# A change to a kernel

A Trainium2 kernel in Tile for eight cores. Each change is traced through the code before it is run; then its result is given, and at the end why.

## The inputs

From the reference program:

~~~python
D_MODEL = 1024
BATCH = 1
SEQ = 2048
DEPTH = 1
N_MIXERS = 2
N_LRU = (DEPTH + N_MIXERS - 1) // N_MIXERS
N_SSD = DEPTH // N_MIXERS
CONV_W = 4
EPS = 1e-6
LRU_WIDTH = D_MODEL
LRU_HEADS = 8
LRU_BLOCK = LRU_WIDTH // LRU_HEADS
LRU_C = 8.0
SSD_D_INNER = 2 * D_MODEL
SSD_HEAD_DIM = 64
SSD_HEADS = SSD_D_INNER // SSD_HEAD_DIM
SSD_GROUPS = 4
SSD_HPG = SSD_HEADS // SSD_GROUPS
SSD_STATE = 128
SSD_CHUNK = 128
SSD_CONV_DIM = SSD_D_INNER + 2 * SSD_GROUPS * SSD_STATE
SSD_IN_DIM = SSD_D_INNER + SSD_CONV_DIM + SSD_HEADS
N_EXPERTS = 16
N_EXPERT_GROUPS = 4
EXPERTS_PER_GROUP = N_EXPERTS // N_EXPERT_GROUPS
TOP_K = 2
D_EXPERT = D_MODEL // 4
kernel_name = "hybrid_rglru_ssd_grouped_moe_adaln"
~~~

The reference program's inputs, by name, type and shape, before any split over the cores:

~~~text
x: bfloat16 [1, 2048, 1024]
c: bfloat16 [1, 1024]
ada_w: bfloat16 [1, 1024, 6144]
ada_b: bfloat16 [1, 6144]
norm1_g: bfloat16 [1, 1024]
norm2_g: bfloat16 [1, 1024]
lru_w_in: bfloat16 [1, 1024, 2048]
lru_conv_w: bfloat16 [1, 4, 1024]
lru_conv_b: bfloat16 [1, 1024]
lru_wa: bfloat16 [1, 8, 128, 128]
lru_ba: bfloat16 [1, 1024]
lru_wx: bfloat16 [1, 8, 128, 128]
lru_bx: bfloat16 [1, 1024]
lru_lambda: bfloat16 [1, 1024]
lru_w_out: bfloat16 [1, 1024, 1024]
ssd_w_in: bfloat16 [0, 1024, 5152]
ssd_conv_w: bfloat16 [0, 4, 3072]
ssd_conv_b: bfloat16 [0, 3072]
ssd_dt_bias: bfloat16 [0, 32]
ssd_a_log: bfloat16 [0, 32]
ssd_d: bfloat16 [0, 32]
ssd_norm_g: bfloat16 [0, 2048]
ssd_w_out: bfloat16 [0, 2048, 1024]
router_w: bfloat16 [1024, 16]
router_b: bfloat16 [16]
moe_w_gate: bfloat16 [1, 16, 1024, 256]
moe_w_up: bfloat16 [1, 16, 1024, 256]
moe_w_down: bfloat16 [1, 16, 256, 1024]
final_norm_g: bfloat16 [1024]
~~~

## The kernel

This version passes the check below. Parts that the changes do not touch are left out, as marked.

~~~python
import math
import concourse.bass as bass
from concourse.libnrt import PhysicalAddress, get_dma_mask_from_physical, logical_to_physical_core_id
from concourse import mybir
BF = mybir.dt.bfloat16
F32 = mybir.dt.float32
I32 = mybir.dt.int32
AF = mybir.ActivationFunctionType
OP = mybir.AluOpType
AX = mybir.AxisListType
EIGHT = ("core_a", "core_b", "hbm")
GROUPS = [list(range(8))]
EPS = 1e-6
TILES = (6, 14)
BATCHES = (2, 2, 2, 1, 1, 1, 1)
def input_shard_spec():
    return {
        "lru_conv_w": (None, None, EIGHT),
        "lru_conv_b": (None, EIGHT),
        "lru_wa": (None, EIGHT, None, None),
        "lru_ba": (None, EIGHT),
        "lru_wx": (None, EIGHT, None, None),
        "lru_bx": (None, EIGHT),
        "lru_lambda": (None, EIGHT),
    }
def kernel(tc, ins, outs):
    nc = tc.nc
    out = outs[0]
    pid = nc.partition_id()
    eid = pid // 2
    half = pid % 2
    V, S, G, T = nc.vector, nc.scalar, nc.gpsimd, nc.tensor
    ET = mybir.EngineType
    with (
# ... lines 35 to 38 left out
        tc.tile_pool(name="dr", bufs=1, space=bass.MemoryType.DRAM) as dp,
# ... lines 40 to 43 left out
    ):
        def bank(name):
            return pp.tile([128, 512], F32, name=name, tag="bank")
        def abank(name):
            return ap_.tile([128, 512], F32, name=name, tag="acc")
        def tbank(name):
            return tp.tile([128, 8, 128], BF, name=name, tag="tbank")
        def gate(dst, src):
            V.tensor_copy(dst, src)
# ... lines 53 to 59 left out
        ct = cp.tile([128, 8], BF, name="ct")
        def load_x(h):
            t = bp.tile([128, 1024], BF, name=f"x{h}")
            for s in range(2):
                nc.sync.dma_start(out=t[s * 64 : s * 64 + 64, :], in_=xv[h, s, bass.ds(pid, 1)].rearrange("o i n -> (o i) n"))
            xt.append(t)
        S.preload_act_table_set("natural_log_exp_and_others")
        rowsA = cp.tile([16, 128], BF, name="rowsA")
        rowsB = cp.tile([8, 128], BF, name="rowsB")
        warm = cp.tile([128, 1], F32, name="warm")
        V.memset(warm[:], 0.0)
        ones = cp.tile([128, 128], BF, name="ones")
        V.memset(ones[:], 1.0)
        mhalf = cp.tile([128, 1], F32, name="mhalf")
        V.memset(mhalf[:], -0.5)
        epst = cp.tile([128, 1], F32, name="epst")
        V.memset(epst[:], EPS)
        lnh = cp.tile([128, 1], F32, name="lnh")
        V.memset(lnh[:], math.log(0.5))
        identf = cp.tile([128, 128], F32, name="identf")
        G.memset(identf[:], 1.0)
        G.affine_select(out=identf[:], in_=identf[:], compare_op=OP.is_equal, fill=0.0, base=0, pattern=[[-1, 128]], channel_multiplier=1)
        ident = cp.tile([128, 128], BF, name="ident")
# ... lines 83 to 85 left out
        adabA = cp.tile([1, 256], BF, name="adabA")
# ... lines 87 to 90 left out
        adaA = mp.tile([128, 8, 256], BF, name="adaA", tag="ada")
        nc.sync.dma_start(out=adaA[:], in_=adaw[:, :, bass.ds(pid * 256, 256)])
        load_x(1)
        win = mp.tile([128, 8, 2, 128], BF, name="win", tag="win")
# ... lines 95 to 100 left out
        wax = mp.tile([128, 2, 128], BF, name="wax")
        goff = pid * 256 + 2048 + eid // 2 * 2048
        adab = cp.tile([1, 256], BF, name="adab")
        adabB = cp.tile([1, 256], BF, name="adabB")
        rb = cp.tile([1, 16], BF, name="rb")
        rw = cp.tile([128, 8, 16], BF, name="rw")
        def late_loads():
            nc.sync.dma_start(out=wax[:, 0, :], in_=ins["lru_wa"][0, 0])
            nc.sync.dma_start(out=wax[:, 1, :], in_=ins["lru_wx"][0, 0])
            nc.sync.dma_start(out=adab[:], in_=ins["ada_b"][:, bass.ds(goff, 256)])
            nc.sync.dma_start(out=adabB[:], in_=ins["ada_b"][:, bass.ds(pid * 256 + 3072, 256)])
            nc.sync.dma_start(out=rb[:], in_=ins["router_b"].rearrange("(o e) -> o e", o=1))
            nc.sync.dma_start(out=rw[:], in_=ins["router_w"].rearrange("(k p) e -> p k e", p=128))
        def rstd_from(ss, name):
            ms = sp.tile([128, 1], F32, name=f"ms_{name}", tag="ms")
            V.tensor_scalar(ms[:], ss, 1.0 / 1024, EPS, OP.mult, OP.add)
            r = sp.tile([128, 1], F32, name=f"r_{name}", tag="rstd")
            G.tensor_tensor(r[:], ms[:], mhalf[:], OP.pow)
            return r
        hA = [bp.tile([128, 2, 4096], BF, name=f"hA{h}", tag=f"H{h}") for h in range(2)]
        modA = cp.tile([128, 8, 2], F32, name="modA")
        modB = cp.tile([128, 8, 2], F32, name="modB")
        g12 = cp.tile([128, 2, 1024], BF, name="g12")
        Vall = cp.tile([128, 8, 16], BF, name="Vall")
        yr = [bp.tile([128, 8, 128], BF, name=f"yr{h}") for h in range(2)]
        x1d = dp.tile([2048, 1024], BF, name="x1d")
        meta = cp.tile([128, 16, 10], BF, name="meta")
        def send_in(cc, sems, o, i, **kw):
            r = sems.pop(0)
            inc = cc.remote_dma_broadcast_einops(o, i, remote_sem=r, **kw)
            cc.wait_inc(r, inc, acquire=[o])
        def coll(stream, o, i, **kw):
            send_in(rcc, rsems, o, i, **kw)
        cneg = cp.tile([128, 8], F32, name="cneg")
        cond = cp.tile([128, 8], BF, name="cond")
# ... lines 136 to 139 left out
        def mod_cols(w, brow, name):
            mps = bank(f"modp{name}")
            for n in range(2):
                for k in range(8):
                    T.matmul(mps[:, n : n + 1], lhsT=w[:, k, n * 128 : n * 128 + 128], rhs=cond[:, k : k + 1], start=(k == 0), stop=False)
                T.matmul(mps[:, n : n + 1], lhsT=brow[0:1, n * 128 : n * 128 + 128], rhs=ones[0:1, 0:1], start=False, stop=True)
            own = cp.tile([128, 2], F32, name=f"mod_own{name}")
            V.tensor_copy(own[:], mps[:, 0:2])
            return own
        def normed(h):
            junk = sp.tile([128, 1024], BF, name="junk", tag="junk", bufs=1)
            ss = sp.tile([128, 1], F32, name="ss", tag="ss")
            S.activation(junk[:], xt[h][:], AF.Square, accum_out=ss[:])
            r = rstd_from(ss[:], f"n1{h}")
            xn = sp.tile([128, 1024], BF, name="xn", tag="xn")
            V.tensor_scalar(xn[:], xt[h][:], r[:], None, OP.mult)
            return xn
        hn = []
        with tc.collective(replica_groups=GROUPS, shared_outs=[hA[0][:], hA[1][:], modA[:]], sems=5, stream="a") as cc:
            sems = list(cc.sems)
            def gather_x(h, xn, between=None):
                pt = tbank(f"pt{h}")
                for k in range(8):
                    T.transpose(pt[:, k, :], xn[:, k * 128 : (k + 1) * 128], ident[:])
                own = mp.tile([128, 2, 8, 64], BF, name=f"own{h}")
                for q in range(2):
                    V.tensor_copy(own[:, q], pt[:, :, q * 64 : q * 64 + 64])
                    send_in(cc, sems, hA[h][:, q].rearrange("p (r f) -> p r f", r=8), own[:, q].rearrange("p k t -> p (k t)"), repeat="R p f -> S p R f")
                    if between is not None and q == 0:
                        between()
                    hn.append(hA[h][:, q].rearrange("p (r k t) -> p r k t", r=8, k=8))
            xTt = []
            def flip_x(h):
                pt = pp.tile([128, 8, 128], BF, name=f"xT{h}", tag="bank")
                for k in range(8):
                    T.transpose(pt[:, k, :], xt[h][:, k * 128 : (k + 1) * 128], ident[:])
                t = mp.tile([128, 8, 128], BF, name=f"xTt{h}")
                S.copy(t[:], pt[:])
                xTt.append(t)
            xn0 = normed(0)
            flip_x(0)
            def send_mod():
                mA = mod_cols(adaA, adabA, "A")
                send_in(cc, sems, modA[:], mA[:], repeat="R p f -> S p R f")
# ... lines 184 to 194 left out
        iota = cp.tile([128, 128], I32, name="iota")
        G.iota(iota[:], pattern=[[1, 128]], base=0, channel_multiplier=0)
        pidx = cp.tile([128, 1], I32, name="pidx")
        G.iota(pidx[:], pattern=[[1, 1]], base=0, channel_multiplier=1)
        qi = cp.tile([128, 16], I32, name="qi")
        G.iota(qi[:], pattern=[[1024, 2], [64, 8]], base=0, channel_multiplier=0)
        thi = cp.tile([128, 8, 4, 17], I32, name="thi")
        G.iota(thi[:], pattern=[[0, 8], [0, 4], [128, 17]], base=0, channel_multiplier=0)
        trif = cp.tile([128, 128], F32, name="trif")
        G.memset(trif[:], 1.0)
        G.affine_select(out=trif[:], in_=trif[:], compare_op=OP.is_ge, fill=0.0, base=0, pattern=[[1, 128]], channel_multiplier=-1)
        ltg = cp.tile([128, 4, 4], F32, name="ltg")
        G.memset(ltg[:], 1.0)
        G.affine_select(out=ltg[:], in_=ltg[:], compare_op=OP.is_gt, fill=0.0, base=0, pattern=[[1, 4], [-1, 4]], channel_multiplier=0)
        condr = mp.tile([128, 8, 128], BF, name="condr")
        G.tensor_copy(condr[:], cond[:, :, None].to_broadcast([128, 8, 128]))
        thr = cp.tile([128, 8, 4, 17], F32, name="thr")
        G.tensor_copy(thr[:], thi[:])
        G.affine_select(out=thr[:, 0:4], in_=thr[:, 0:4], compare_op=OP.is_gt, fill=1e9, base=0, pattern=[[1, 4], [-1, 4], [0, 17]], channel_multiplier=0)
        G.affine_select(out=thr[:, 4:8], in_=thr[:, 4:8], compare_op=OP.is_equal, fill=1e9, base=0, pattern=[[1, 4], [-1, 4], [0, 17]], channel_multiplier=0)
# ... lines 215 to 220 left out
        cols = cp.tile([128, 24], F32, name="cols")
# ... lines 222 to 224 left out
        a1 = cp.tile([128, 8], F32, name="a1")
        V.scalar_tensor_tensor(a1[:], shsc[:, 8:16], 1.0, cols[:, 0:8], OP.add, OP.mult)
        b1 = cp.tile([128, 8], BF, name="b1")
        V.tensor_copy(b1[:], shsc[:, 0:8])
        wins = mp.tile([128, 8, 2, 128], BF, name="wins")
        binc = cp.tile([128, 2], F32, name="binc")
        def scaled_in(t):
            for k in range(8):
                V.tensor_scalar(wins[:, k, t], win[:, k, t], a1[:, k : k + 1], None, OP.mult)
            bps = bank("bps")
            for k in range(8):
                T.matmul(bps[:, 0:1], lhsT=win[:, k, t, :], rhs=b1[:, k : k + 1], start=(k == 0), stop=(k == 7))
            V.tensor_copy(binc[:, t : t + 1], bps[:, 0:1])
        scaled_in(1)
        hba = cp.tile([128, 2], F32, name="hba")
        V.tensor_scalar(hba[:], cols[:, 21:23], 0.5, None, OP.mult)
        lam = cols[:, 23:24]
        ab = cp.tile([128, 1], F32, name="ab")
        S.activation(ab[:], lam, AF.Abs)
        ex = cp.tile([128, 1], F32, name="ex")
        S.activation(ex[:], ab[:], AF.Exp, scale=-1.0)
        lnv = cp.tile([128, 1], F32, name="lnv")
        S.activation(lnv[:], ex[:], AF.Ln, bias=1.0)
        mx = cp.tile([128, 1], F32, name="mx")
        V.tensor_scalar(mx[:], lam, -1.0, 0.0, OP.mult, OP.max)
        c1 = cp.tile([128, 1], F32, name="c1")
        V.tensor_scalar(c1[:], lnv[:], mx[:], -4.0, OP.add, OP.mult)
        c1b = cp.tile([128, 1], F32, name="c1b")
        V.tensor_scalar(c1b[:], c1[:], -2.0**-22, None, OP.add)
        diag = mp.tile([128, 4, 128], BF, name="diag")
        for k in range(4):
            V.tensor_scalar(diag[:, k, :], ident[:], cols[:, 16 + k : 17 + k], None, OP.mult)
        xbr = mp.tile([128, 3 + 2048], BF, name="xbr")
        V.memset(xbr[:, 0:3], 0.0)
        yT = [mp.tile([128, 8, 2, 64], BF, name=f"yT{h}") for h in range(2)]
# ... lines 260 to 262 left out
        def inproj(s, t):
            if t:
                p = tp.tile([128, 512], F32, name="px", tag="tbank")
            else:
                p = pgs[s] = bank("pg")
            for k in range(8):
                T.matmul(p[:], lhsT=wins[:, k, t, :], rhs=hn[s][:, :, k, :], start=(k == 0), stop=(k == 7))
            if t:
                pxs[s] = p
        def pre(s):
            c0 = 3 + s * 512
            V.tensor_scalar(xbr[:, c0 : c0 + 512], pxs[s][:], binc[:, 1:2], None, OP.add)
        def gelu(s):
            gel[s] = mp.tile([128, 512], BF, name="gel", bufs=4)
            S.activation(gel[s][:], pgs[s][:], AF.Gelu_apprx_tanh, bias=binc[:, 0:1])
        def conv(s):
            c0 = s * 512
            pc = bank("pc")
            for k in range(4):
                T.matmul(pc[:], lhsT=diag[:, k, :], rhs=xbr[:, c0 + k : c0 + k + 512], start=(k == 0), stop=(k == 3))
            pcs[s] = pc
        def biased(s):
            pc = pcs[s]
            xbs[s] = mp.tile([128, 512], BF, name="xb", bufs=2)
            V.tensor_scalar(xbs[s][:], pc[:], cols[:, 20:21], None, OP.add)
        def gates(s):
            pr, pi = abank("pr"), abank("pi")
            T.matmul(pr[:], lhsT=wax[:, 0, :], rhs=xbs[s][:], start=True, stop=True)
            T.matmul(pi[:], lhsT=wax[:, 1, :], rhs=xbs[s][:], start=True, stop=True)
            prs[s] = (pr, pi)
        def tanhs(s):
            pr, pi = prs[s]
            trs[s] = mp.tile([128, 512], F32, name="tr", bufs=2)
            ti = mp.tile([128, 512], BF, name="ti", bufs=2)
            S.activation(trs[s][:], pr[:], AF.Tanh, scale=0.5, bias=hba[:, 0:1])
            S.activation(ti[:], pi[:], AF.Tanh, scale=0.5, bias=hba[:, 1:2])
            tis[s] = ti
        def gated(s):
            ti = tis[s]
            ixs[s] = mp.tile([128, 512], BF, name="ix", bufs=2)
            V.scalar_tensor_tensor(ixs[s][:], ti[:], 1.0, xbs[s][:], OP.add, OP.mult)
        def decay(s):
            avs[s] = mp.tile([128, 512], F32, name="av", bufs=2)
            S.activation(avs[s][:], trs[s][:], AF.Exp, scale=c1[:], bias=c1b[:])
        def squared(s):
            ws[s] = mp.tile([128, 512], F32, name="w", bufs=2)
            V.scalar_tensor_tensor(ws[s][:], avs[s][:], 1.0 - 2.0**-23, avs[s][:], OP.min, OP.mult)
        def sqrt(s):
            S.activation(ws[s][:], ws[s][:], AF.Ln, scale=-1.0, bias=1.0)
            sqs[s] = mp.tile([128, 512], BF, name="sq", bufs=2)
            S.activation(sqs[s][:], ws[s][:], AF.Exp, scale=0.5, bias=lnh[:])
        hss = {}
        def bv(s):
            b = mp.tile([128, 512], BF, name="bv", bufs=2)
            V.tensor_tensor(b[:], ixs[s][:], sqs[s][:], OP.mult)
            return b
        def scan(s, b):
            hss[s] = mp.tile([128, 512], BF, name="hs", bufs=2)
            V.tensor_tensor_scan(hss[s][:], avs[s][:], b[:], 0.0 if s == 0 else hss[s - 1][:, 511:512], OP.mult, OP.add)
        def out_gate(s):
            V.tensor_tensor(yT[s // 2][:, :, s % 2, :], hss[s][:].rearrange("p (r t) -> p r t", r=8), gel[s][:].rearrange("p (r t) -> p r t", r=8), OP.mult)
        def recur(s):
            scan(s, bv(s))
            out_gate(s)
        def exchange(h):
            coll("y", yr[h][:], yT[h][:].rearrange("p r s t -> p r (s t)"), rearrange="R p S f -> S p R f")
        def table(name):
            S.preload_act_table_set(name)
        LNEXP, GELU, SILU = "natural_log_exp_and_others", "gelu_apprx_tanh_and_others", "silu_and_others"
# ... lines 332 to 334 left out
        adaG = mp.tile([128, 8, 256], BF, name="adaG", tag="ada")
        adaB = mp.tile([128, 8, 256], BF, name="adaB", tag="win")
        wown = mp.tile([128, 1024], BF, name="wown")
        wov = ins["lru_w_out"][0].rearrange("(k p) n -> p k n", p=128)
        wout = wp.tile([128, 8, 1024], BF, name="wout", tag="W")
        wgu = wp.tile([128, 4, 8, 512], BF, name="wgu")
        wd = wp.tile([128, 4, 2, 1024], BF, name="wd")
        fgs = {n: cp.tile([64 * n, 512], BF, name=f"fg{n}") for n in (1, 2)}
        def load_out(q, src):
            gate(wout[0:1, q * 4, 0:1], src)
            nc.sync.dma_start(out=wout[:, q * 4 : q * 4 + 4], in_=wov[:, q * 4 : q * 4 + 4])
        def load_down(g, src):
            gate(wd[0:1, g, 0, 0:1], src)
            nc.sync.dma_start(out=wd[:, g], in_=ins["moe_w_down"][0, bass.ds(eid + 4 * g, 1)].rearrange("o (k p) d -> p (o k) d", p=128))
        def load_up(g, n, src):
            gate(wgu[0:1, g, 0, n * 256 : n * 256 + 1], src)
            nc.sync.dma_start(out=wgu[:, g, :, n * 256 : n * 256 + 256], in_=ins[("moe_w_gate", "moe_w_up")[n]][0, bass.ds(eid + 4 * g, 1)].rearrange("o (k p) f -> p (o k) f", p=128))
        def fold_g2(g, k, e=V):
            e.tensor_tensor(wd[:, g, k], wd[:, g, k], g12[:, 1, :], OP.mult)
# ... lines 354 to 379 left out
        iotaf = cp.tile([128, 128], F32, name="iotaf")
        V.tensor_copy(iotaf[:], iota[:])
        iotab = cp.tile([128, 128], BF, name="iotab")
        V.tensor_copy(iotab[:], iota[:])
        tri = cp.tile([128, 128], BF, name="tri")
        V.tensor_copy(tri[:], trif[:])
        lt = cp.tile([128, 4, 4, 4], F32, name="lt")
        V.tensor_copy(lt[:], ltg[:, None, :, :].to_broadcast([128, 4, 4, 4]))
        tki_ = cp.tile([128, 2], I32, name="tki_")
        V.tensor_single_scalar(tki_[:, 0:1], pidx[:], 63, OP.bitwise_and)
        V.tensor_single_scalar(tki_[:, 1:2], pidx[:], 6, OP.logical_shift_right)
        tkf = cp.tile([128, 2], F32, name="tkf")
        V.tensor_copy(tkf[:], tki_[:])
        V.tensor_scalar(tkf[:, 1:2], tkf[:, 1:2], 512.0, None, OP.mult)
        tokB = cp.tile([128, 16], F32, name="tokB")
        V.tensor_copy(tokB[:], qi[:])
        V.tensor_scalar(tokB[:], tokB[:], tkf[:, 1:2], None, OP.add)
        p31i = cp.tile([128, 1], I32, name="p31i")
        V.tensor_single_scalar(p31i[:], pidx[:], 31, OP.bitwise_and)
        p31 = cp.tile([128, 1], F32, name="p31")
        V.tensor_copy(p31[:], p31i[:])
        selz = cp.tile([128, 224], BF, name="selz")
        V.memset(selz[:], 0.0)
        V.tensor_scalar(selz[:, 96:128], iotaf[:, 0:32], p31[:], None, OP.is_equal)
        rst0 = cp.tile([128, 4, 16], F32, name="rst0")
        V.memset(rst0[:], 1.0)
        V.memset(rst0[:, :, 0:1], 0.0)
        rst1 = cp.tile([128, 4, 8], F32, name="rst1")
        V.tensor_copy(rst1[:], rst0[:, :, 0:8])
        trim = cp.tile([128, 128], BF, name="trim")
# ... lines 410 to 421 left out
        g12o = cp.tile([128, 256], BF, name="g12o")
# ... lines 423 to 439 left out
        wt = pp.tile([128, 8, 128], BF, name="wt", tag="bank")
# ... lines 441 to 452 left out
        woT = mp.tile([128, 8, 128], BF, name="woT")
# ... lines 454 to 458 left out
        a2 = cp.tile([128, 8], F32, name="a2")
        V.scalar_tensor_tensor(a2[:], shsc2[:, 8:16], 1.0, cols[:, 8:16], OP.add, OP.mult)
        b2 = cp.tile([128, 8], F32, name="b2")
        V.tensor_copy(b2[:], shsc2[:, 0:8])
        def halves(f, hl):
            V.tensor_copy(hl[:, :, 0, :], f[:])
            V.tensor_tensor(hl[:, :, 1, :], f[:], hl[:, :, 0, :], OP.subtract)
        rwf = cp.tile([128, 8, 16], F32, name="rwf")
        V.tensor_tensor(rwf[:], rw[:], a2[:, :, None].to_broadcast([128, 8, 16]), OP.mult)
        rwbf = mp.tile([128, 8, 16], F32, name="rwbf")
# ... lines 469 to 472 left out
        rwg = cp.tile([128, 8, 16], BF, name="rwg")
        V.tensor_tensor(rwg[:], rwf[:], g1p[:, 0:8, None].to_broadcast([128, 8, 16]), OP.mult)
        gated(3)
        rwh = cp.tile([128, 8, 2, 16], BF, name="rwh")
        halves(rwf, rwh)
        rwb = mp.tile([128, 8, 2, 16], BF, name="rwb")
# ... lines 479 to 485 left out
        vown = cp.tile([128, 16], BF, name="vown")
# ... lines 487 to 500 left out
        lb = cp.tile([128, 16], F32, name="lb")
        V.tensor_reduce(lb[:], lbp[:, 0:272].rearrange("p (k e) -> p e k", e=16), AX.X, OP.add)
        for h in range(2):
            t = cp.tile([128, 16], F32, name=f"xl{h}")
# ... lines 505 to 511 left out
        def residual(h, n):
            if n == 0:
                x1bs[h] = bp.tile([128, 1024], BF, name=f"x1b{h}")
                ss2s[h] = sp.tile([128, 2], F32, name="ss2")
# ... lines 516 to 524 left out
        def add_residual(h, n):
            x1b, po = x1bs[h], pos_[h, n]
            c = slice(n * 512, n * 512 + 512)
            t1 = sp.tile([128, 512], F32, name="t1")
            V.tensor_tensor(t1[:], po[:], g12[:, 0, c], OP.mult)
            V.tensor_tensor(x1b[:, c], t1[:], xt[h][:, c], OP.add)
        def squares(h, n):
            c = slice(n * 512, n * 512 + 512)
            junk = sp.tile([128, 1024], BF, name="junk", tag="junk", bufs=1)
            S.activation(junk[:, c], x1bs[h][:, c], AF.Square, accum_out=ss2s[h][:, n : n + 1])
        def send_rows(h, q):
            coll("r", x1d[h * 1024 + q * 512 : h * 1024 + q * 512 + 512].rearrange("(r i) n -> r i n", r=8), x1bs[h][q * 64 : q * 64 + 64], repeat="R i n -> S R i n")
        mts = {}
        def route(h, fill=()):
            fill = list(fill)
            lp, ss2 = lps[h], ss2s[h]
            ss = sp.tile([128, 1], F32, name="ss", tag="ss")
            V.tensor_reduce(ss[:], ss2[:], AX.X, OP.add)
            r = sp.tile([128, 1], F32, name=f"r_n2{h}", tag="rstd")
            S.activation(r[:], ss[:], AF.Ln, scale=1.0 / 1024, bias=epst[:])
            S.activation(r[:], r[:], AF.Exp, scale=-0.5)
            lg = sp.tile([128, 16], F32, name="lg")
# ... lines 547 to 552 left out
            nm = sp.tile([128, 1], F32, name="nm")
            V.tensor_reduce(nm[:], lg[:], AX.X, OP.max, negate=True)
            e = sp.tile([128, 4, 4], F32, name="e")
# ... lines 556 to 560 left out
            gt = sp.tile(shp, F32, name="gt4")
            ge = sp.tile(shp, F32, name="ge4")
# ... lines 563 to 565 left out
            mt = mts[h] = sp.tile([128, 10], BF, name="mt")
# ... lines 567 to 573 left out
            rk = sp.tile([128, 4, 4], F32, name="rk4")
            V.tensor_reduce(rk[:], gt[:], AX.X, OP.add)
            yield
            top = sp.tile([128, 4, 4], F32, name="top")
            V.scalar_tensor_tensor(top[:], rk[:], 1.5, e[:], OP.is_lt, OP.mult)
            yield
            gs = sp.tile([128, 4], F32, name="gs")
            V.tensor_reduce(gs[:], top[:], AX.X, OP.add)
            yield
            gm = sp.tile([128, 1], F32, name="gm")
            V.tensor_reduce(gm[:], gs[:], AX.X, OP.max)
            yield
            eq = sp.tile([128, 4], F32, name="eq")
# ... lines 587 to 589 left out
            cum = sp.tile([128, 4], F32, name="cum")
            V.tensor_tensor_scan(cum[:], ones[:, 0:4], eq[:], 0.0, OP.mult, OP.add)
            yield
            ohf = sp.tile([128, 4], F32, name="ohf")
# ... lines 594 to 598 left out
            g4 = sp.tile([128, 4], F32, name="g4")
# ... lines 600 to 604 left out
        def run(*gens):
            todo = [[g, 0] for g in gens]
            while todo:
                for it in list(todo):
                    if it[1]:
                        it[1] -= 1
                        continue
                    r = next(it[0], "end")
                    if r == "end":
                        todo.remove(it)
                    elif isinstance(r, int):
                        it[1] = r
        def chain(*gens):
            for g in gens:
                yield from g
        def folds(*gk):
            for g, k in gk:
                yield 4
                fold_g2(g, k)
# ... lines 624 to 641 left out
        def second_half():
            scan(3, bv3)
            yield
            out_gate(3)
            exchange(1)
            send_rows(0, 0)
            yield
# ... lines 649 to 653 left out
        for _ in range(9):
            wp_ = bank("wp_")
            T.matmul(wp_[:], lhsT=ident[:], rhs=hss[2][:], start=True, stop=True)
        for n in range(2):
            residual(1, n)
        add_residual(1, 0)
        squares(1, 0)
        for n, t in fgs.items():
            gate(t[0:1, 0:1], x1bs[1][0:1, 0:1])
            gate(t[32 * n : 32 * n + 1, 0:1], x1bs[1][32 * n : 32 * n + 1, 0:1])
            for m in range(2):
                nc.sync.dma_start(out=t[32 * n * m : 32 * n * m + 32 * n, :], in_=ins["final_norm_g"][m * 512 : m * 512 + 512].rearrange("(o n) -> o n", o=1).to_broadcast([32 * n, 512]))
        def rest_of_second():
            yield 3
            add_residual(1, 1)
            squares(1, 1)
            yield 5
            yield from route(1)
        mx_pool.__exit__(None, None, None)
        with tc.sbuf_pool(name="moe", bufs=1) as kp:
            rA = bp.tile([128, 8, 1024], BF, name="rA", tag="H0")
            rB = kp.tile([128, 2, 1024], BF, name="rB")
            recv = [rA[:, j] for j in range(8)] + [rB[:, j] for j in range(2)]
            ogA = bp.tile([128, 8, 1024], BF, name="ogA", tag="H1")
            ogB = wp.tile([128, 8, 1024], BF, name="ogB", tag="W")
            ogC = kp.tile([128, 4, 1024], BF, name="ogC")
            ogs = [ogA[:, 0:4], ogA[:, 4:8], ogB[:, 0:4], ogB[:, 4:6], ogB[:, 6:8], ogC[:, 0:2], ogC[:, 2:4]]
            left = cp.tile([128, 16, 4], BF, name="left")
            def sort(ps):
                NT, Q = TILES[ps], (8, 16)[ps]
                NJ = NT // 2
                m = meta[:, 0:Q]
                oh = (m[:, :, 0:4] if ps == 0 else left[:]).rearrange("p q g -> p g q")
                cps = bank("cps")
                W = 4 * Q
                tot = cps[:, 0:W].rearrange("p (g q) -> p g q", g=4)
                cmt = cps[:, W : 2 * W].rearrange("p (g q) -> p g q", g=4)
                yield "cps"
                T.matmul(tot, lhsT=ones[:], rhs=oh, start=True, stop=True)
                T.matmul(cmt, lhsT=trim[:], rhs=oh, start=True, stop=True)
                inc = kp.tile([128, 4, Q], F32, name=f"inc{ps}")
                V.tensor_tensor_scan(inc[:].rearrange("p g q -> p (g q)"), (rst1, rst0)[ps][:].rearrange("p g q -> p (g q)"), cps[:, 0:W], 0.0, OP.mult, OP.add)
                yield
                R, I0, I1 = ((8, 1, 9), (4, 0, 16))[ps]
                cmp = kp.tile([128, R, 4, I1 - I0], F32, name=f"cmp{ps}")
                V.tensor_tensor(cmp[:], inc[:, None, :, Q - 1 : Q].to_broadcast([128, R, 4, I1 - I0]), thr[:, 0:R, :, I0:I1], (OP.is_ge, OP.is_gt)[ps])
                yield
                base = kp.tile([128, R], F32, name=f"base{ps}")
                V.tensor_reduce(base[:], cmp[:].rearrange("p r g i -> p r (g i)"), AX.X, OP.add)
                yield
                rank_ = kp.tile([128, 4, Q], F32, name=f"rank{ps}")
                V.tensor_tensor(rank_[:], cmt, inc[:], OP.add)
                yield
                pm = kp.tile([128, 4, Q], F32, name=f"pm{ps}")
                V.scalar_tensor_tensor(pm[:], base[:, 0:4, None].to_broadcast([128, 4, Q]), 128.0, rank_[:], OP.mult, OP.add)
                yield
                if ps == 0:
                    lim = kp.tile([128, 4], F32, name="lim")
                    lim2 = kp.tile([128, 4], F32, name="lim2")
                    V.tensor_scalar(lim[:], base[:, 0:4], -128.0, 128.0 * NT, OP.mult, OP.add)
                    yield
                    V.scalar_tensor_tensor(lim2[:], base[:, 4:8], 128.0, lim[:], OP.mult, OP.min)
                    ok = kp.tile([128, 4, Q], F32, name="ok")
# ... lines 717 to 721 left out
                    yield
                else:
                    V.tensor_tensor(pm[:], pm[:], oh, OP.mult)
                    yield
                pos = kp.tile([128, Q], F32, name=f"pos{ps}")
                V.tensor_reduce(pos[:], pm[:].rearrange("p g q -> p q g"), AX.X, OP.add)
                yield
                posi = kp.tile([128, Q], I32, name=f"posi{ps}")
                V.tensor_scalar(posi[:], pos[:], -1.0, None, OP.add)
                yield
                hl = kp.tile([128, 2, Q], I32, name=f"hl{ps}")
# ... lines 733 to 736 left out
                hlb = kp.tile([128, 2, Q], BF, name=f"hlb{ps}")
                V.tensor_copy(hlb[:], hl[:])
                yield
                ahot = kp.tile([128, Q, NT], BF, name=f"ahot{ps}")
                V.tensor_tensor(ahot[:], iotab[:, None, 0:NT].to_broadcast([128, Q, NT]), hlb[:, 0, :, None].to_broadcast([128, Q, NT]), OP.is_equal)
                yield
                val = kp.tile([128, Q, 6], BF, name=f"val{ps}")
                G.tensor_copy(val[:, :, 0:1], m[:, :, bass.ds(4 + eid, 1)])
                G.tensor_copy(val[:, :, 1], tkf[:, 0:1].to_broadcast([128, Q]))
                G.tensor_copy(val[:, :, 2], tokB[:, 0:Q])
                G.tensor_copy(val[:, :, 3:5], m[:, :, 8:10])
                G.memset(val[:, :, 5:6], -4096.0)
                rr = kp.tile([128, Q, NT, 6], BF, name=f"rr{ps}")
                G.tensor_tensor(rr[:], ahot[:, :, :, None].to_broadcast([128, Q, NT, 6]), val[:, :, None, :].to_broadcast([128, Q, NT, 6]), OP.mult)
                bhot = kp.tile([128, Q, 128], BF, name=f"bhot{ps}")
                for q in range(0, Q, 8):
# ... lines 753 to 756 left out
                for q in range(Q):
                    T.matmul(srt[:, 0 : NT * 6], lhsT=bhot[:, q, :], rhs=rr[:, q].rearrange("p t v -> p (t v)"), start=(q == 0), stop=(q == Q - 1))
                sv = kp.tile([128, NT, 6], F32, name=f"sv{ps}")
                V.tensor_copy(sv[:].rearrange("p t v -> p (t v)"), srt[:, 0 : NT * 6])
                yield
                me = kp.tile([128, NJ, 6], F32, name=f"me{ps}")
                V.tensor_copy(me[:], sv[:].rearrange("p (j h) v -> p h j v", h=2)[:, bass.ds(half, 1), :, :].rearrange("p o j v -> p (o j) v"))
                yield
                tki = kp.tile([128, NJ], I32, name=f"tki{ps}")
                V.tensor_tensor(tki[:], me[:, :, 1], me[:, :, 2], OP.add)
                d = ds[ps] = dict(me=me, tki=tki, sv=sv, x1=x1d[0:1024, :] if ps == 0 else x1d[:, :])
                yield "tki"
                rs = kp.tile([128, NJ], F32, name=f"rs{ps}")
                V.tensor_tensor(rs[:], me[:, :, 3], me[:, :, 4], OP.add)
                yield
                mine = iotab[0:1, 0:NT].rearrange("p (j h) -> p h j", h=2)[:, bass.ds(half, 1), :].rearrange("p o j -> p j o")
                cmg = kp.tile([1, NJ, 3], F32, name=f"cmg{ps}")
                V.tensor_tensor(cmg[:], mine.to_broadcast([1, NJ, 3]), base[0:1, None, 1:4].to_broadcast([1, NJ, 3]), OP.is_ge)
                yield
                nsf = kp.tile([1, NJ], F32, name=f"nsf{ps}")
                V.tensor_reduce(nsf[:], cmg[:], AX.X, OP.add)
                yield
                ns = kp.tile([1, NJ], I32, name=f"ns{ps}")
# ... lines 780 to 784 left out
            def leftover(d):
                oh, ok = d["rest"]
                V.tensor_tensor(left[:, 0:8].rearrange("p q g -> p g q"), oh, ok[:], OP.subtract)
            def final_index(ps):
                d, NT = ds[ps], TILES[ps]
                tg = kp.tile([128, NT], F32, name=f"tg{ps}")
                V.tensor_reduce(tg[:], d["sv"][:, :, 1:3], AX.X, OP.add)
                d["ts"] = kp.tile([128, NT], I32, name=f"ts{ps}")
                V.scalar_tensor_tensor(d["ts"][:], d["sv"][:, :, 5], 4096.0, tg[:], OP.add, OP.add)
            todo = [(ps, j) for ps in range(2) for j in range(TILES[ps] // 2)]
            N = len(todo)
            ds, xg, xns, hTs, pts, ats, acts, regs, pgus = {}, {}, {}, {}, {}, {}, {}, {}, {}
            def fetch(i):
                ps, j = todo[i]
                d = ds[ps]
                xg[i] = kp.tile([128, 1024], BF, name="xg", bufs=5)
                G.indirect_dma_start(out=xg[i][:], out_offset=None, in_=d["x1"], in_offset=bass.IndirectOffsetOnAxis(ap=d["tki"][:, j : j + 1], axis=0))
            def norm(i):
                ps, j = todo[i]
                xns[i] = kp.tile([128, 1024], BF, name="xn2", bufs=2)
                V.tensor_scalar(xns[i][:], xg[i][:], ds[ps]["rs"][:, j : j + 1], None, OP.mult)
            def flip(i, spare=False):
                pts[i] = [pp.tile([128, 8, 128], BF, name=n, tag="bank") if spare else tbank(n) for n in ("ptv", "pts")]
                for k in range(8):
                    T.transpose(pts[i][k % 2][:, k // 2, :], xns[i][:, k * 128 : (k + 1) * 128], ident[:])
            def modulate(i, between=None):
                hTs[i] = [kp.tile([128, 4, 128], BF, name=f"hT{u}", bufs=2) for u in range(2)]
                for k in range(8):
                    if k % 2 == 0:
                        V.tensor_scalar(hTs[i][0][:, k // 2, :], pts[i][0][:, k // 2, :], a2[:, k : k + 1], b2[:, k : k + 1], OP.mult, OP.add)
                        if between is not None:
                            between()
                    else:
                        S.activation(hTs[i][1][:, k // 2, :], pts[i][1][:, k // 2, :], AF.Identity, bias=b2[:, k : k + 1], scale=a2[:, k : k + 1])
            def group_of(i):
                ps, j = todo[i]
                regs[i] = T.value_load(ds[ps]["ns"][0:1, j : j + 1], min_val=0, max_val=3)
            def expert(i):
                pgus[i] = bank("pgu")
                for k in range(8):
                    T.matmul(pgus[i][:], lhsT=hTs[i][k % 2][:, k // 2, :], rhs=wgu[:, bass.ds(regs[i], 1), k, :].rearrange("p o f -> p (o f)"), start=(k == 0), stop=(k == 7))
            def swish(i):
                sl = kp.tile([128, 256], BF, name="sl", bufs=2)
                S.activation(sl[:], pgus[i][:, 0:256], AF.Silu)
                return sl
            def glu(i, sl):
                ps, j = todo[i]
                acts[i] = kp.tile([128, 256], BF, name="act", bufs=2)
                V.scalar_tensor_tensor(acts[i][:], sl[:], ds[ps]["me"][:, j, 0:1], pgus[i][:, 256:512], OP.mult, OP.mult)
            def flip_act(i):
                ats[i] = pp.tile([128, 8, 128], BF, name="at", tag="bank")
                for k in range(2):
                    T.transpose(ats[i][:, k, :], acts[i][:, k * 128 : (k + 1) * 128], ident[:])
            def take_act(i):
                at = ats[i]
                ats[i] = kp.tile([128, 2, 128], BF, name="aT", bufs=2)
                V.tensor_copy(ats[i][:], at[:, 0:2, :])
            e4 = kp.tile([128, 4], F32, name="e4")
            G.memset(e4[:], 0.0)
            G.memset(e4[:, 0:1], 1.0)
            adds = kp.tile([128, 1], F32, name="adds")
            G.tensor_copy(adds[:], e4[:, bass.ds(eid, 1)])
            identx = kp.tile([128, 128], BF, name="identx")
            G.tensor_tensor(identx[:], ident[:], adds[:].to_broadcast([128, 128]), OP.mult)
            def down(i, tail=False):
                po = [bank("pd0"), bank("pd1")]
                if tail:
                    T.matmul(po[1][:], lhsT=identx[:], rhs=xg[i][:, 512:1024], start=True, stop=False)
                for m in range(2):
                    for k in range(2):
                        T.matmul(po[m][:], lhsT=ats[i][:, k, :], rhs=wd[:, bass.ds(regs[i], 1), k, m * 512 : m * 512 + 512].rearrange("p o f -> p (o f)"), start=(k == 0 and not (tail and m)), stop=(k == 1))
                return po
            def give(i, po, tail=False):
                part = kp.tile([128, 1024], BF, name="part", bufs=2)
                for m in range(2):
                    c = slice(m * 512, m * 512 + 512)
                    if tail and m:
                        S.copy(part[:, c], po[m][:])
                    else:
                        V.scalar_tensor_tensor(part[:, c], xg[i][:, c], adds[:], po[m][:], OP.mult, OP.add)
                send_in(cc, sems, recv[i], part[:], rearrange="R (S a) f -> S (R a) f")
            pairs = {}
            for n in (1, 2):
                p = pairs[n] = kp.tile([64 * n, 64 * n], F32, name=f"pair{n}")
                for m in range(2):
                    G.tensor_tensor(p[:, 32 * n * m : 32 * n * m + 32 * n], identf[0 : 64 * n, 0 : 32 * n], identf[0 : 64 * n, 32 * n : 64 * n], OP.add)
            def tf32(name):
                return tp.tile([128, 512], F32, name=name, tag="tbank")
            def collect(b, place=abank):
                nr, first = BATCHES[b], sum(BATCHES[:b])
                n = 64 * nr
                acc = place("acc")
                for j in range(nr):
                    for m in range(2):
                        q = m * nr + j
                        T.matmul(acc[0:n], lhsT=selz[:, 96 - 32 * q : 96 - 32 * q + n], rhs=recv[first + j][:, m * 512 : m * 512 + 512], start=(j, m) == (0, 0), stop=(j, m) == (nr - 1, 1))
                return b, n, acc
            def square(b, n, acc):
                ss = sp.tile([128, 1], F32, name="ss", tag="ss")
                junk = sp.tile([128, 1024], BF, name="junk", tag="junk", bufs=1)
                S.activation(junk[0:n, 0:512], acc[0:n], AF.Square, accum_out=ss[0:n])
                return ss
            def pair_up(n, ss, place=abank):
                pr = place("pair")
                T.matmul(pr[0:n, 0:1], lhsT=pairs[n // 64][:], rhs=ss[0:n], start=True, stop=True)
                return pr
            def final_rstd(n, pr, tail=False):
                r = sp.tile([128, 1], F32, name="rf", tag="rstd")
                if tail:
                    S.activation(r[0:n], pr[0:n, 0:1], AF.Ln, scale=1.0 / 1024, bias=epst[0:n])
                    S.activation(r[0:n], r[0:n], AF.Exp, scale=-0.5)
                    return r
                ms = sp.tile([128, 1], F32, name="msf", tag="ms")
                V.tensor_scalar(ms[0:n], pr[0:n, 0:1], 1.0 / 1024, EPS, OP.mult, OP.add)
                G.tensor_tensor(r[0:n], ms[0:n], mhalf[0:n], OP.pow)
                return r
            def to_first(sem, og, o, nt):
                for arm in tc.SwitchCoreId([ET.Pool], n=128):
                    me = arm.logical % 8
                    first = arm.logical - me
                    masks = [get_dma_mask_from_physical(logical_to_physical_core_id(first + r), logical_to_physical_core_id(first)) for r in range(8)]
                    to = PhysicalAddress.from_phys(logical_to_physical_core_id(first), node_id=0)
                    for t in range(nt):
                        for m in range(2):
                            cc.remote_dma(
                                og[me * 16 : me * 16 + 16, t, m * 512 : m * 512 + 512],
                                o[(m * nt + t) * 16 : (m * nt + t) * 16 + 16, :],
                                remote_sem=sem,
                                pid=to.pnc,
                                routing_id=to.rid,
                                dma_engine_mask=masks[me],
                            )
                    if me == 0:
                        cc.wait_inc(sem, 2 * nt * sum(m.bit_count() for m in masks), acquire=[og])
            def emit(b, n, acc, r):
                o = kp.tile([128, 512], BF, name="o", bufs=2)
                V.scalar_tensor_tensor(o[0:n], acc[0:n], r[0:n], fgs[n // 64][:], OP.mult, OP.mult)
                to_first(sems.pop(0), ogs[b], o, n // 32)
            def weigh(b, n, acc):
                t = kp.tile([128, 512], F32, name="tfg", bufs=2)
                V.tensor_tensor(t[0:n], acc[0:n], fgs[n // 64][:], OP.mult)
                return t
            def emit_last(b, n, t, r):
                o = kp.tile([128, 512], BF, name="o", bufs=2)
                V.tensor_scalar(o[0:n], t[0:n], r[0:n], None, OP.mult)
                to_first(sems.pop(0), ogs[b], o, n // 32)
            def scatter(b, ts):
                for arm in tc.SwitchCoreId([ET.Pool], n=128):
                    if arm.logical % 8:
                        continue
                    for t in ts:
                        ps, j = todo[sum(BATCHES[:b]) + t // 2]
                        c = 2 * j + t % 2
                        i = G.indirect_dma_start(out=out[0], out_offset=bass.IndirectOffsetOnAxis(ap=ds[ps]["ts"][:, c : c + 1], axis=0), in_=ogs[b][:, t, :], in_offset=None, oob_is_err=False)
                        tc.declare_no_dep(i.ins, group="out", reason="disjoint rows")
                        tc.add_to_no_dep_group("out", i.ins)
            def until(g, label):
                while next(g, label) != label:
                    pass
            def first_tokens():
                yield from sort(0)
                for i in range(3):
                    fetch(i)
# ... lines 948 to 951 left out
            S.preload_act_table_set("silu_and_others")
            leftover(ds[0])
            def warm_pe(n, w=wgu):
                for g in range(n):
                    wp_ = bank("wp_")
                    T.matmul(wp_[:], lhsT=ident[:], rhs=wgu[:, g % 4, 0, :] if g < 4 else wd[:, g % 4, 1, 0:512], start=True, stop=True)
            warm_pe(9)
            for i in range(3):
                group_of(i)
# ... lines 961 to 963 left out
            modulate(0)
            warm_pe(1)
            flip(1, spare=True)
            V.tensor_copy(left[:, 8:16], meta[:, 8:16, 0:4])
            with tc.collective(replica_groups=GROUPS, shared_outs=[rA[:], rB[:], ogA[:], ogB[:], ogC[:]], sems=N + 7, stream="ret") as cc:
                sems = list(cc.sems)
                second = sort(1)
                until(second, "cps")
                def step():
                    next(second)
                def steps(n):
                    for _ in range(n):
                        next(second)
# ... lines 977 to 1017 left out
                done = ss = None
                behind = {5: (0, range(2)), 6: (0, range(2, 4)), 7: (1, range(2))}
                gather = {5: 1, 7: 2, 8: 3}
                for i in range(3, N):
# ... lines 1022 to 1027 left out
                    if done is not None:
                        done = (*done, final_rstd(done[1], pair_up(done[1], ss)))
                    if i == N - 1:
                        break
# ... lines 1032 to 1034 left out
                    if i == 4:
                        first = collect(0)
                        ss = square(*first)
                    po = down(i - 1)
                    flip_act(i)
                    if i == 4:
                        pr = pair_up(first[1], ss)
                    fin = collect(gather[i]) if i in gather else None
                    give(i - 1, po)
                    take_act(i)
                    if i + 3 < N:
                        fetch(i + 3)
                    if i == 8:
                        scatter(1, range(2, 4))
                    if done is not None:
                        emit(*done)
                        done = None
                    if i == 4:
                        r = final_rstd(first[1], pr)
                    if i + 2 < N:
                        norm(i + 2)
                    if i == 4:
                        emit(*first, r)
                    if fin is not None:
                        ss = square(*fin)
                        done = fin
                    if i in behind:
                        scatter(*behind[i])
                glu(i, sl)
                po = down(i - 1, True)
                flip_act(i)
                give(i - 1, po, True)
                take_act(i)
                scatter(2, range(2))
                po = down(i, True)
                emit(*done)
                give(i, po, True)
                scatter(2, range(2, 4))
                scatter(3, range(2))
                warm_pe(1)
                f7 = collect(4, tf32)
                s7 = square(*f7)
                t7 = weigh(*f7)
                warm_pe(2)
                r7 = final_rstd(f7[1], pair_up(f7[1], s7, tf32), True)
                emit_last(*f7[0:2], t7, r7)
                warm_pe(2)
                f8 = collect(5, abank)
                s8 = square(*f8)
                t8 = weigh(*f8)
                f9 = collect(6, bank)
                r8 = final_rstd(f8[1], pair_up(f8[1], s8, abank), True)
                emit_last(*f8[0:2], t8, r8)
                scatter(4, range(2))
                s9 = square(*f9)
                t9 = weigh(*f9)
                r9 = final_rstd(f9[1], pair_up(f9[1], s9, bank), True)
                emit_last(*f9[0:2], t9, r9)
                scatter(5, range(2))
                scatter(6, range(2))
~~~

## The check

Each version is built for the chip and then run in the instruction-level simulator with its race detector on. The run must end, and the outputs must be finite and agree with the reference within bounds. A version can fail by a data race, a semaphore race, a deadlock, NaN or inf, wrong values, a read of memory that it has not written, or a refusal by the build. The simulator fills memory that was never written with NaN and refuses most reads of bytes that still belong to an earlier tile. Tile gives a tile its slot at its first write; tiles of one tag take their slots in the order in which the code first writes them, while other ready work may be reordered; a deadlock over slots is found when the kernel is built.

## Change 1, to the kernel above

~~~diff
--- before.py
+++ after.py
@@ -904,18 +904,16 @@
                     first = arm.logical - me
                     masks = [get_dma_mask_from_physical(logical_to_physical_core_id(first + r), logical_to_physical_core_id(first)) for r in range(8)]
                     to = PhysicalAddress.from_phys(logical_to_physical_core_id(first), node_id=0)
-                    for t in range(nt):
-                        for m in range(2):
-                            cc.remote_dma(
-                                og[me * 16 : me * 16 + 16, t, m * 512 : m * 512 + 512],
-                                o[(m * nt + t) * 16 : (m * nt + t) * 16 + 16, :],
-                                remote_sem=sem,
-                                pid=to.pnc,
-                                routing_id=to.rid,
-                                dma_engine_mask=masks[me],
-                            )
+                    cc.remote_dma(
+                        og[me * 16 : me * 16 + 16].rearrange("a t (m f) -> a t m f", m=2),
+                        o[0 : 32 * nt].rearrange("(m t a) f -> a t m f", m=2, t=nt),
+                        remote_sem=sem,
+                        pid=to.pnc,
+                        routing_id=to.rid,
+                        dma_engine_mask=masks[me],
+                    )
                     if me == 0:
-                        cc.wait_inc(sem, 2 * nt * sum(m.bit_count() for m in masks), acquire=[og])
+                        cc.wait_inc(sem, sum(m.bit_count() for m in masks), acquire=[og])
             def emit(b, n, acc, r):
                 o = kp.tile([128, 512], BF, name="o", bufs=2)
                 V.scalar_tensor_tensor(o[0:n], acc[0:n], r[0:n], fgs[n // 64][:], OP.mult, OP.mult)
~~~

### Trace

1. The diff has one hunk, in `to_first`, with three effects.
 - The `for t` / `for m` loops and their `2 * nt` calls of `cc.remote_dma` become one call. Its destination is `og[me * 16 : me * 16 + 16].rearrange("a t (m f) -> a t m f", m=2)`.
 - The source becomes `o[0 : 32 * nt].rearrange("(m t a) f -> a t m f", m=2, t=nt)`, a view of tile `o`, tag `o`, bufs=2.
 - The wait on core 0 drops the factor `2 * nt`.
 No PSUM bank, pool tag or pool size changes.

2. Shapes first. `emit` and `emit_last` call `to_first(sems.pop(0), ogs[b], o, n // 32)` with `n = 64 * nr`. For b=0, nr=2, n=128 and nt=4. The source is `o[0:128]`, split as m=2, t=4, a=16, giving [16, 4, 2, 512]. The destination `ogs[0] = ogA[:, 0:4]` gives [16, 4, 1024], viewed as [16, 4, 2, 512]. For b=2, the slot is `ogB[:, 0:4]` and the shape is the same. For b=3 (middle) and b=6 (last), n=64 and nt=2: `o[0:64]` splits as 2·2·16, and `ogB[:, 4:6]` and `ogC[:, 2:4]` give [16, 2, 2, 512]. All the sizes agree, and `32 * nt` equals n, so no row beyond those written by `o[0:n]` is named logically.

3. Is the logical mapping the same? The old call for (t, m) reads rows `(m * nt + t) * 16` to +16. In the new view, row index (m, t, a) is `(m * nt + t) * 16 + a`. For nt=4, t=1, m=1, the old rows are 80 to 95 and the new rows are 80+a. The destination `og[..., t, m * 512 : m * 512 + 512]` is element (a, t, m, f). The intended permutation is identical, so any fault must come from how the hardware walks the pattern.

4. Could the semaphore count be met wrongly or never? Before, each sender made `2 * nt` calls with mask `masks[me]`, and core 0 waited for `2 * nt * sum(m.bit_count() for m in masks)`. That makes one call worth `masks[me].bit_count()` increments. With b=0, each sender made eight calls and now makes one, so the total over senders is `sum(m.bit_count() for m in masks)`, exactly the new wait. The `m` of the generator has its own scope, so the removed loop variable does not matter. Each batch pops its own semaphore; `sems=N + 7` with N = 3 + 7 = 10 supplies ten for `give` and seven for the batches. This count closes.

5. Does removing the loop lose an order? The writer of `o` is the vector instruction just before `to_first`, and the read is still by a `cc.remote_dma` given a view of `o`. The tile dependency therefore covers the tile's own bytes, including its reuse at bufs=2. On the receiver, `acquire=[og]` still precedes the reads in `scatter`. The arms still select Pool on each core. Nothing here is lost for the bytes of `o` itself.

6. The destination as a DMA operand: dim 0 is 16 partitions, `me * 16` to +16, with me=0 giving 0..15 and me=7 giving 112..127. The later dims t, m and f step inside a partition: t by 1024 elements, m by 512, f by 1. For nt=4 that is 8 KiB contiguous per partition, inside the slice. The destination is legal.

7. The source as a DMA operand: `o` is [128, 512] BF, a row of 512 elements or 1024 bytes. In [step, count] form with nt=4 the view is [row, 16], [16·row, 4], [64·row, 2], [1, 512]. The t and m dims step whole partitions, and they are not dim 0. The old source, `o[(m * nt + t) * 16 : ... + 16, :]`, had its only partition step in dim 0, because each (t, m) was its own DMA with its own start partition.

8. Is a later dim allowed to change the partition? The Trainium skill's DMA page says no for a non-leading dim that steps whole partitions. Such a pattern builds and runs, but the generator takes the partition from dim 0 and applies the later steps inside that partition's row. The page's exemption is for a destination walked through a DGE shape register; this is a source. Nothing in the printed lines turns the call back into separate transfers; the body of `remote_dma` is not printed.

9. Walking the addresses by that rule, b=0: partition a (0..15), byte base(o). For t=0, m=0 the bytes base to base+1024 are right. For t=1 the offset is 16·512 elements = 8192 elements = 16 KiB. For t=3 it is 48 KiB. For m=1, t=0 it is 64·512 elements = 64 KiB, and for m=1, t=3 it is 112 KiB. Tile `o` occupies 1 KiB per slot, so seven of the eight runs lie outside `o`, in the same 16 partitions. Rows 16..127 of `o` are never sent. For b=3, nt=2, the offsets are 16, 32 and 48 KiB; three of four runs lie outside. The same holds for b=6.

10. What lies there? `o` comes from the "moe" pool; its base depends on pool lines partly left out, so exact tiles cannot be named. Reaching 113 KiB past `o`, in a partition with about 208 KiB usable, the runs may fall in other tiles, in bytes never written, or past the end. The dependency on `o` orders none of these bytes against their writers, so a race report is possible too. If every touched byte were let through, `out` would receive wrong rows through `scatter`.

11. Could the build stop first? The skill says this class of pattern builds, with only the plain transposed form rejected. A refusal specific to `remote_dma` cannot be read from the code. Should the simulator index partitions flatly, the values would be those of step 3 and the version would pass; that remains the residual chance.

12. Weighing: shapes, counts and ordering hold. The one fault is the source pattern of step 7, met at the first `emit` (b=0, i=4) on every core and on every schedule. Its direct form is a read outside tile `o`, up to 112 KiB past its start, in memory that is another tile's or unwritten. Wrong values, a race or a builder refusal are later or less supported forms. The forecast is an out-of-tile read.

Verdict before the run: it reads memory that it has not written, or goes out of bounds (chance of passing: 21 in 100).

### Result

The version was refused by the build.

~~~text
AssertionError: expected contiguous dims after the partition dim: ap=[[512, 16], [8192, 4], [32768, 2], [1, 512]]
~~~

## Trying a fix

Step 7 found it: the message's [[512, 16], [8192, 4], [32768, 2], [1, 512]] is the source view at nt=4, whose t and m steps are 16 and 64 rows of `o`. A repair that keeps the single send with an on-chip source needs each partition's t and m runs adjacent before it; local copies supply that.

~~~diff
--- before.py
+++ after.py
@@ -900,4 +900,8 @@
                 return r
             def to_first(sem, og, o, nt):
+                st = kp.tile([16, nt, 1024], BF, name="st", tag="bhot1")
+                for t in range(nt):
+                    for m in range(2):
+                        nc.sync.dma_start(out=st[:, t, m * 512 : m * 512 + 512], in_=o[(m * nt + t) * 16 : (m * nt + t) * 16 + 16, :])
                 for arm in tc.SwitchCoreId([ET.Pool], n=128):
                     me = arm.logical % 8
@@ -906,6 +910,6 @@
                     to = PhysicalAddress.from_phys(logical_to_physical_core_id(first), node_id=0)
                     cc.remote_dma(
-                        og[me * 16 : me * 16 + 16].rearrange("a t (m f) -> a t m f", m=2),
-                        o[0 : 32 * nt].rearrange("(m t a) f -> a t m f", m=2, t=nt),
+                        og[me * 16 : me * 16 + 16],
+                        st[:],
                         remote_sem=sem,
                         pid=to.pnc,
~~~

Tile `st` holds 16 partitions with adjacent t and m runs, so both operands of the single send are contiguous after dim 0, and the count stays one call per sender. The stage takes the slot of `bhot1`, last read before the first `emit`; the slot grows from 4 to 8 KiB. Risks are SBUF space, since some pool lines are left out, a limit on the 8 KiB run per partition, and waits on the one slot. These look smaller than the cured fault. Chance of passing: 72 in 100.

The patched version passed the check.

The run confirms that the single send with both operands contiguous after dim 0 builds and passes the check; the patched version was not run on a chip. The patch cures the fault and keeps one remote call per batch. It adds `2 * nt` local copies before each send, and `st` has one slot, so the next batch's copies wait until the previous send has read it. A tag of its own with `bufs=2` would let the next batch's copies start before that, if space allows.

## Why change 1 failed

The rule comes from the message: after the partition dim, an on-chip operand of `cc.remote_dma` must be one contiguous run; the message shows this for the source. A row block that later dims step through whole partitions breaks it, and the assertion ends the build. Before the change, each call named 16 rows of `o` from their own start partition, so its only partition step was in dim 0 and the rest was one row.

On a chip. The build refuses this version, so no program exists and nothing reaches a chip.

The trace in hindsight. Steps 7 to 9 found the right operand and the right steps. Step 11 went wrong in its use of "The skill says this class of pattern builds". The Trainium skill's DMA page does say so of such a pattern, but `cc.remote_dma` has an assertion of its own, which refuses the call while the kernel is built. From step 8 on the trace took the general statement as settling what this call would do. The close of step 11 is false too: even if the simulator indexed partitions flatly, the version would not pass, because it is never built.

What could have been noticed: the printed source of `cc.remote_dma` was a plain block of rows, `o[(m * nt + t) * 16 : (m * nt + t) * 16 + 16, :]`, so the new call was the first printed call of `cc.remote_dma` with an operand that steps partitions in later dims. An illegal operand ranks before any effect of running it. Step 12 ranked them the other way, calling a builder refusal one of the "later or less supported forms", and so its forecast was wrong as well.

Steps 9, 10 and 12 followed execution that never began. The out-of-tile read and the possible race of step 10 have the same source and were not run; the patched version has no such pattern. Steps 2 and 4 to 6 hold. The close of step 3, "any fault must come from how the hardware walks the pattern", leaves out a check made while the kernel is built, which is where the fault appeared.

To carry over. When several `remote_dma` calls are folded into one by a rearrange, write out the [step, count] list of each on-chip operand and check that everything after the partition dim is one contiguous run. Where a later dim steps whole rows, weigh a refusal by the builder before any wrong read.
